# A change to a kernel

A Trainium2 kernel in Tile for eight cores. Each change is traced through the code before it is run; then its result is given, and at the end why.

## The inputs

From the reference program:

~~~python
D_MODEL = 1024
BATCH = 1
SEQ = 256
DEPTH = 2
CTX_LEN = 256
GRID_W = 64
ROPE_DIM = 32
ROPE_BASE = 10000.0
DA_HEADS = 6
DA_QK = ROPE_DIM
DA_V = 2 * DA_QK
NA_HEADS = 6
NA_DIM = 64
NA_KH = 8
NA_KW = 16
MLA_HEADS = 4
MLA_Q_RANK = 256
MLA_KV_RANK = 128
MLA_NOPE = 64
MLA_ROPE = ROPE_DIM
MLA_V = 64
MIX_WIDTH = DA_HEADS * DA_V + NA_HEADS * NA_DIM + MLA_HEADS * MLA_V
SPLITS = (DA_HEADS * 2 * DA_QK, DA_HEADS * 2 * DA_QK, DA_HEADS * DA_V,
          NA_HEADS * NA_DIM, NA_HEADS * NA_DIM, NA_HEADS * NA_DIM,
          MLA_Q_RANK, MLA_KV_RANK, MLA_ROPE)
W_IN_COLS = sum(SPLITS)
SPLIT_POINTS = tuple(int(v) for v in np.cumsum(SPLITS)[:-1])
DA_SCALE = DA_QK ** -0.5
NA_SCALE = NA_DIM ** -0.5
MLA_SCALE = (MLA_NOPE + MLA_ROPE) ** -0.5
D_FF = 2816
CONV_W = 3
Q_BLOCK = 128
LN_EPS = 1e-6
NEG_INF = -1e30
DEEPNORM_ALPHA = (2 * DEPTH) ** 0.25
DEEPNORM_BETA = (8 * DEPTH) ** -0.25
kernel_name = "hybrid_diffmla_natten_convffn_dit"
~~~

The reference program's inputs, by name, type and shape, before any split over the cores:

~~~text
x: bfloat16 [1, 256, 1024]
c: bfloat16 [1, 1024]
ctx: bfloat16 [1, 256, 1024]
c_ctx: bfloat16 [1024]
w_ada: bfloat16 [2, 1024, 6144]
b_ada: bfloat16 [2, 6144]
w_in: bfloat16 [2, 1024, 2720]
lam_q1: bfloat16 [2, 32]
lam_k1: bfloat16 [2, 32]
lam_q2: bfloat16 [2, 32]
lam_k2: bfloat16 [2, 32]
diff_norm_w: bfloat16 [2, 64]
na_rpb: bfloat16 [2, 6, 15, 31]
mla_q_norm_w: bfloat16 [2, 256]
mla_kv_norm_w: bfloat16 [2, 128]
w_uq: bfloat16 [2, 256, 384]
w_ukv: bfloat16 [2, 128, 512]
w_out: bfloat16 [2, 1024, 1024]
ln1_g: bfloat16 [2, 1024]
ln1_b: bfloat16 [2, 1024]
w_up: bfloat16 [2, 1024, 5632]
conv_w: bfloat16 [2, 3, 5632]
conv_b: bfloat16 [2, 5632]
w_down: bfloat16 [2, 2816, 1024]
ln2_g: bfloat16 [2, 1024]
ln2_b: bfloat16 [2, 1024]
~~~

## The kernel

This version passes the check below. Parts that the changes do not touch are left out, as marked.

~~~python
import math
import numpy as np
import ml_dtypes
import concourse.bass as bass
from concourse import mybir
A = mybir.AluOpType
AF = mybir.ActivationFunctionType
AX = mybir.AxisListType
BF = mybir.dt.bfloat16
H = mybir.dt.float16
FR = mybir.dt.float32r
F32 = mybir.dt.float32
ALL = ("core_a", "core_b", "hbm")
GROUPS = [list(range(8))]
L = 2
ALPHA = (2 * L) ** 0.25
EPS = 1e-6
DA_SCALE = 32 ** -0.5
MLA_SCALE = 96 ** -0.5
def input_shard_spec():
    return {
        "x": (None, ALL, None),
# ... lines 23 to 29 left out
    ident = np.eye(128)
# ... lines 31 to 36 left out
    perm = np.zeros((128, 128))
# ... lines 38 to 73 left out
def kernel(tc, ins, outs):
# ... lines 75 to 80 left out
    pid = nc.partition_id()
# ... lines 82 to 84 left out
    V, S, G, P, SY = nc.vector, nc.scalar, nc.gpsimd, nc.tensor, nc.sync
    with tc.sbuf_pool(name="sb", bufs=1) as sb, tc.psum_pool(name="ps", bufs=8) as pp:
        cnt = [0]
        def T(shape, dt, name, **kw):
            cnt[0] += 1
            return sb.tile(shape, dt, name=f"{name}_{cnt[0]}", **kw)
        def PS(dt=F32, cols=512):
            cnt[0] += 1
            return pp.tile([128, cols], dt, name=f"ps_{cnt[0]}", tag="b")
# ... lines 94 to 97 left out
        SY.dma_start(out=blkt[:], in_=cf_d[:, 576:704])
        blk = blkt[:]
        cb = T([128, 512], BF, "cb")
        SY.dma_start(out=cb[:], in_=cb_d[:, :])
        ident, rot, perm, ones = (cb[:, i * 128:(i + 1) * 128] for i in range(4))
# ... lines 103 to 108 left out
        wada, win, wout, wup, wdn = {}, {}, {}, {}, {}
        def load_ada(l):
            wada[l] = T([128, 8, 768], BF, "wada", tag="wada", bufs=1)
            src = ins["w_ada"][l].rearrange("(k p) c -> p k c", p=128)
            for h in range(4):
                SY.dma_start(out=wada[l][:, 2 * h:2 * h + 2, :], in_=src[:, 2 * h:2 * h + 2, :])
# ... lines 115 to 118 left out
        brow = T([12, 128], BF, "brow")
        S.dma_start(out=brow[:], in_=ins["b_ada"].rearrange("l (i p) -> (l i) p", p=128))
        bsel = T([12, 48], BF, "bsel")
        S.dma_start(out=bsel[:], in_=z_d[0:12, 127:175])
        wuq, wuqr, wukv, gcat, wml = {}, {}, {}, {}, {}
        rp0 = T([32, L, 15], BF, "rp0")
        rp = T([32, 2, L, 2, 4], BF, "rp")
# ... lines 126 to 129 left out
        pair = nc.s_assert_within(is_7, 0, 1)
        def load_attn(l):
            w = ins["w_in"][l]
            wml[l] = T([128, 8, 448], BF, "wml")
            SY.dma_start(out=wml[l][:, :, 0:416], in_=w[:, 2304:2720].rearrange("(k p) c -> p k c", p=128))
            gcat[l] = T([128, 3], BF, "gcat")
            SY.dma_start(out=gcat[l][:, 0:2], in_=ins["mla_q_norm_w"][l, :].rearrange("(k p) -> p k", p=128))
            SY.dma_start(out=gcat[l][:, 2:3], in_=ins["mla_kv_norm_w"][l, :].unsqueeze(1))
            win[l] = T([128, 8, 384], BF, "win")
            for dst, seg in enumerate((0, 3, 1, 4, 2, 5)):
                SY.dma_start(out=win[l][:, :, dst * 64:dst * 64 + 64], in_=w[:, bass.ds(head * 64 + seg * 384, 64)].rearrange("(k p) c -> p k c", p=128))
            wuq[l] = T([128, 2, 192], BF, "wuq")
            wukv[l] = T([128, 256], BF, "wukv")
            SY.dma_start(out=wuq[l][:], in_=ins["w_uq"][l, :, bass.ds(pair * 192, 192)].rearrange("(k p) c -> p k c", p=128))
            SY.dma_start(out=wukv[l][:], in_=ins["w_ukv"][l, :, bass.ds(pair * 256, 256)])
        def rot_cols(l):
            src = wml[l][:, :, 384:416].rearrange("p k (x h d) -> p k x h d", h=2, d=8)
            dst = wml[l][:, :, 416:448].rearrange("p k (x h d) -> p k x h d", h=2, d=8)
            G.tensor_scalar(out=dst[:, :, :, 0, :], in0=src[:, :, :, 1, :], scalar1=-1.0, scalar2=None, op0=A.mult)
            G.tensor_copy(out=dst[:, :, :, 1, :], in_=src[:, :, :, 0, :])
            wuqr[l] = T([128, 2, 2, 32], BF, "wuqr")
            for c in range(2):
                src = wuq[l][:, c, :].rearrange("p (a m) -> p a m", a=2)[:, :, 64:96].rearrange("p a (x h d) -> p a x h d", h=2, d=8)
                dst = wuqr[l][:, c].rearrange("p a (x h d) -> p a x h d", h=2, d=8)
                G.tensor_scalar(out=dst[:, :, :, 0, :], in0=src[:, :, :, 1, :], scalar1=-1.0, scalar2=None, op0=A.mult)
                G.tensor_copy(out=dst[:, :, :, 1, :], in_=src[:, :, :, 0, :])
        load_attn(0)
        SY.dma_start(out=zc[:], in_=z_d[:, 0:127])
        for ll in range(L):
            SY.dma_start(out=rp0[0:31, ll, :], in_=ins["na_rpb"][ll, bass.ds(head, 1), :, :].rearrange("o r d -> d (o r)"))
        lamt = T([128, 4, L, 32], BF, "lamt")
# ... lines 161 to 163 left out
        SY.dma_start(out=dnw[:], in_=ins["diff_norm_w"][:, :].rearrange("l d -> d l"))
        lnp, conv = {}, {}
        def load_ln(l, nms):
            for nm in nms:
                t = T([128, 256], BF, nm)
                SY.dma_start(out=t[:], in_=ins[nm][l].rearrange("(j f) -> j f", f=256).unsqueeze(1).broadcast_to([4, 32, 256]))
                lnp[l, nm] = t
        def load_out(l):
            wout[l] = T([128, 8, 1024], BF, "wout", tag="wout", bufs=1)
            src = ins["w_out"][l]
            SY.dma_start(out=wout[l][0:64, 0:6, :], in_=src[0:384, :].rearrange("(r p) c -> p r c", p=64))
            SY.dma_start(out=wout[l][64:128, 0:6, :], in_=src[384:768, :].rearrange("(r p) c -> p r c", p=64))
            SY.dma_start(out=wout[l][:, 6:8, :], in_=src[768:1024, :].rearrange("(r p) c -> p r c", p=128))
        def load_conv(l):
            conv[l] = T([4, 704], BF, "conv")
            SY.dma_start(out=conv[l][0:3, :].rearrange("p (h c) -> p h c", h=2), in_=ins["conv_w"][l].rearrange("r (h c) -> r h c", h=2)[:, :, bass.ds(pid * 352, 352)])
            SY.dma_start(out=conv[l][3:4, :].rearrange("p (h c) -> p h c", h=2), in_=ins["conv_b"][l:l + 1].rearrange("r (h c) -> r h c", h=2)[:, :, bass.ds(pid * 352, 352)])
        def load_ffn(l):
            wup[l] = T([128, 8, 704], BF, "wup", tag="wup", bufs=1)
            for h in range(2):
                SY.dma_start(out=wup[l][:, :, h * 352:h * 352 + 352],
                             in_=ins["w_up"][l, :, bass.ds(pid * 352 + h * 2816, 352)].rearrange("(k p) c -> p k c", p=128))
            wdn[l] = T([128, 3, 1024], BF, "wdn", tag="wdn", bufs=1)
            SY.dma_start(out=wdn[l][:, 0:2, :], in_=ins["w_down"][l, 0:256, :].rearrange("(k p) c -> p k c", p=128))
            SY.dma_start(out=wdn[l][0:96, 2, :], in_=ins["w_down"][l, 256:352, :])
        load_conv(0)
        load_conv(1)
        SY.dma_start(out=cf[:], in_=cf_d[:, 0:576])
# ... lines 192 to 194 left out
        V.tensor_copy(out=idh[:], in_=ident)
        idf = T([128, 128], F32, "idf")
        V.tensor_copy(out=idf[:], in_=ident)
# ... lines 198 to 209 left out
        V.tensor_copy(out=blkr[:], in_=blk)
        sel = T([128, 32], F32, "sel")
        V.tensor_scalar(out=sel[:], in0=blk[:, 0:32], scalar1=1024.0, scalar2=None, op0=A.mult)
        lsnd = {}
# ... lines 214 to 217 left out
        V.tensor_scalar(out=nblk[:], in0=blk, scalar1=-1.0, scalar2=None, op0=A.mult)
# ... lines 219 to 222 left out
        kall = T([128, 2, 512], H, "kall")
        kal2 = T([128, 2, 512], H, "kal2")
# ... lines 225 to 230 left out
        V.tensor_scalar(out=chf[:], in0=pc[:, 0:16], scalar1=0.5, scalar2=None, op0=A.mult)
        silf = T([128, 16], F32, "silf")
        V.scalar_tensor_tensor(out=silf[:], in0=cth[:], scalar=1.0, in1=chf[:], op0=A.add, op1=A.mult)
        sil = T([128, 2, 2, 8], H, "sil")
        sv = silf[:].rearrange("p (c k) -> p c k", c=2)
        V.tensor_copy(out=sil[:, :, 0, :], in_=sv)
        V.tensor_tensor(out=sil[:, :, 1, :], in0=sv, in1=sil[:, :, 0, :], op=A.subtract)
        ada, adab = {}, {}
        def ada_layer(l):
            pa = PS()
            P.matmul(pa[:, 0:24], lhsT=brow[:, :], rhs=bsel[:, l * 24:l * 24 + 24], start=True, stop=False)
            for i in range(6):
                o = pa[:, 4 * i:4 * i + 4]
                for k in range(8):
                    P.matmul(o, lhsT=wada[l][:, k, i * 128:i * 128 + 128], rhs=sil[:, :, :, k].rearrange("p c h -> p (c h)"), start=False, stop=(i == 5 and k == 7))
            snd = T([128, 12], F32, "adas")
            V.tensor_reduce(out=snd[:], in_=pa[:, 0:24].rearrange("p (a h) -> p a h", h=2), op=A.add, axis=AX.X)
            rcv = T([128, 8, 12], F32, "adar")
            with tc.collective(replica_groups=GROUPS, shared_outs=[rcv[:]], sems=1, stream="a") as cc:
                inc = cc.remote_dma_broadcast_einops(rcv[:], snd[:], remote_sem=cc.sems[0], repeat="R p f -> S p R f")
                cc.wait_inc(cc.sems[0], inc, acquire=[rcv[:]])
            a = T([128, 48, 2], F32, "ada")
            V.tensor_copy(out=a[:].rearrange("p g c -> p (g c)"), in_=rcv[:].rearrange("p r f -> p (r f)"))
            for v in (1, 4):
                V.tensor_scalar(out=a[:, v * 8:v * 8 + 8, :], in0=a[:, v * 8:v * 8 + 8, :], scalar1=1.0, scalar2=None, op0=A.add)
            ab = T([128, 48, 2], H, "adab")
            V.tensor_copy(out=ab[:], in_=a[:])
            ada[l], adab[l] = a, ab
        gate = {}
        def make_gate(l, v, s):
            pg = PS()
            ci = 0 if s == "x" else 1
            for k in range(8):
                j, h = k // 2, k % 2
                P.matmul(pg[j * 32:j * 32 + 32, h * 128:h * 128 + 128],
                         lhsT=adab[l][:, v * 8 + k, ci:ci + 1].to_broadcast([128, 32]), rhs=ident, start=True, stop=True)
            g = T([128, 256], BF, "gate")
            S.copy(out=g[:], in_=pg[:, 0:256])
            gate[l, v, s] = g
        def together(*gens):
            gens = list(gens)
            while gens:
                for g in list(gens):
                    try:
                        next(g)
                    except StopIteration:
                        gens.remove(g)
# ... lines 278 to 287 left out
        def norm_T(z, mean, rstd):
# ... lines 289 to 291 left out
            for h in range(2):
                P.transpose(pt[:, h * 128:h * 128 + 128], n[:, h * 128:h * 128 + 128], idf[:])
            return pt
        def ag(snd, stream, name):
            rcv = T([128, 8, 256], BF, name, tag="yr", bufs=1)
            with tc.collective(replica_groups=GROUPS, shared_outs=[rcv[:]], sems=1, stream=stream) as cc:
                inc = cc.remote_dma_broadcast_einops(rcv[:], snd[:], remote_sem=cc.sems[0], repeat="R p f -> S p R f")
                cc.wait_inc(cc.sems[0], inc, acquire=[rcv[:]])
            return rcv
        def agk(snd, stream, name, nk=8):
            rcv = T([128, nk, 8, 32], H, name, tag=name, bufs=3 if name == "hT" else 2)
            with tc.collective(replica_groups=GROUPS, shared_outs=[rcv[:]], sems=1, stream=stream) as cc:
                inc = cc.remote_dma_broadcast_einops(rcv[:], snd[:].rearrange("p (k t) -> p k t", t=32), remote_sem=cc.sems[0], repeat="R p k t -> S p k R t")
                cc.wait_inc(cc.sems[0], inc, acquire=[rcv[:]])
            return rcv[:].rearrange("p k r t -> p k (r t)")
        def vecs(l, v, s):
            ci = 0 if s == "x" else 1
            a = ada[l][:, v * 8:v * 8 + 8, ci]
            return a.rearrange("p (j h) -> p h j", h=2)
        def mod_send(pt, l, vsh, s, stream, lo):
            sc = vecs(l, vsh + 1, s).unsqueeze(3).broadcast_to([128, 2, 4, 32])
            sh = vecs(l, vsh, s).unsqueeze(3).broadcast_to([128, 2, 4, 32])
            t = T([128, 2, 4, 32], F32, "modt", tag="modt", bufs=2)
            V.tensor_tensor(out=t[:], in0=pt[:, 0:256].rearrange("p (h j t) -> p h j t", h=2, j=4), in1=sc, op=A.mult)
            if not lo:
                h = T([128, 256], H, "hsnd")
                V.tensor_tensor(out=h[:].rearrange("p (h j t) -> p h j t", h=2, j=4), in0=t[:], in1=sh, op=A.add)
                hT[s] = agk(h, stream, "hT")
                return
            V.tensor_tensor(out=t[:], in0=t[:], in1=sh, op=A.add)
            tf = t[:].rearrange("p h j t -> p (h j t)")
            h = T([128, 256], H, "hsnd")
            V.tensor_copy(out=h[:], in_=tf)
            hl = T([128, 256], H, "hlsnd")
            hT[s] = agk(h, stream, "hT")
            V.tensor_tensor(out=hl[:], in0=tf, in1=h[:], op=A.subtract)
            hsl[s] = (h, hl)
        hsl = {}
        def latents(l, s):
            h, hl = hsl[s]
            pl = PS()
            for step in range(4):
                hx, half = (h, hl)[step // 2], step % 2
                for g in range(4):
                    i = half * 4 + g
                    P.matmul(pl[g * 32:g * 32 + 32, 0:448], lhsT=hx[:, i * 32:i * 32 + 32], rhs=wml[l][:, 2 * g + half, :], start=(step == 0), stop=(step == 3))
            yield
            pr = T([128, 384], FR, "partr", tag="partr", bufs=1)
            S.copy(out=pr[:], in_=pl[:, 0:384])
            part = T([128, 448], F32, "part", tag="part", bufs=2)
            V.tensor_copy(out=part[:], in_=pl[:, 0:448])
            p2 = PS()
            P.matmul(p2[:, 0:384], lhsT=blkr[:], rhs=pr[:], start=True, stop=True)
            yield
            ss = T([128, 2], F32, "lss", tag="lss", bufs=2)
            sq = T([128, 256], F32, "lsq", tag="pt1", bufs=3)
            S.activation(out=sq[:], in_=p2[:, 0:256], func=AF.Square, scale=1024.0 / 16.0, accum_out=ss[:, 0:1])
            S.activation(out=sq[:, 0:128], in_=p2[:, 256:384], func=AF.Square, scale=1024.0 / math.sqrt(128.0), accum_out=ss[:, 1:2])
            rs = T([128, 2], F32, "rs", tag="rs", bufs=4)
            V.tensor_scalar(out=ss[:], in0=ss[:], scalar1=EPS, scalar2=None, op0=A.add)
            G.tensor_tensor(out=rs[:], in0=ss[:], in1=mhalf[:], op=A.pow)
            yield
            D = T([128, 2, 32], F32, "lD", tag="lD", bufs=2)
            V.tensor_tensor(out=D[:], in0=sel[:].unsqueeze(1).broadcast_to([128, 2, 32]), in1=rs[:].unsqueeze(2).broadcast_to([128, 2, 32]), op=A.mult)
            pq = PS()
            for c in range(2 if s == "x" else 1):
                P.matmul(pq[64:96, 96 + c * 32:128 + c * 32], lhsT=part[:, 384 + c * 32:416 + c * 32], rhs=sel[:], start=True, stop=True)
            for c in range(3):
                P.matmul(pq[:, c * 32:c * 32 + 32], lhsT=part[:, c * 128:c * 128 + 128], rhs=D[:, c // 2, :], start=True, stop=True)
            yield
            t = lsnd[s]
            cs = T([128, 3, 32], F32, "lcs", tag="lcs", bufs=2)
            V.tensor_tensor(out=cs[:], in0=pq[:, 0:96].rearrange("p (c t) -> p c t", c=3), in1=gcat[l][:].unsqueeze(2).broadcast_to([128, 3, 32]), op=A.mult)
            if s == "x":
                kk = T([128, 2, 32], F32, "lkk", tag="lkk", bufs=2)
                V.tensor_tensor(out=kk[64:96], in0=pq[64:96, 96:160].rearrange("p (c t) -> p c t", c=2), in1=csown[64:96], op=A.mult)
                V.tensor_copy(out=t[:, 0:3, :], in_=cs[:])
                V.tensor_tensor(out=t[64:96, 6, :], in0=kk[64:96, 0, :], in1=kk[64:96, 1, :], op=A.add)
            else:
                V.tensor_copy(out=t[:, 0:3, :], in_=cs[:])
                V.tensor_copy(out=t[64:96, 6, :], in_=pq[64:96, 96:128])
            S.copy(out=t[96:128, 6, :], in_=t[64:96, 6, :])
            V.tensor_tensor(out=t[:, 3:6, :], in0=cs[:], in1=t[:, 0:3, :], op=A.subtract)
            hL[s] = agk(t[:].rearrange("p k t -> p (k t)"), s + "l", "hL", 7)
            yield
        KK = [(h, j) for h in range(2) for j in range(4)]
        hT, hL = {}, {}
        pts = {}
        def norm0(s):
# ... lines 381 to 387 left out
            pts[s] = norm_T(xraw[s][:], mean, rstd)
            yield
        together(norm0("c"), norm0("x"))
        rot_cols(0)
        ada_layer(0)
        for s in "cx":
            mod_send(pts[s], 0, 0, s, s, True)
        together(latents(0, "c"), latents(0, "x"))
        gt = T([1, 8], H, "gt")
        gd = SY.dma_start(out=gt[0:1, 0:8], in_=hL["x"][0:1, 0, 0:8])
        with tc.issue_after(gd.ins):
            load_out(0)
            load_ln(0, ("ln1_g", "ln1_b"))
            load_ffn(0)
            load_ln(0, ("ln2_g", "ln2_b"))
            load_ada(1)
            load_attn(1)
            load_ln(1, ("ln1_g", "ln1_b", "ln2_g", "ln2_b"))
        lprod = T([128, 2, L, 32], F32, "lprod")
        V.tensor_tensor(out=lprod[:, 0], in0=lamt[:, 0], in1=lamt[:, 1], op=A.mult)
        V.tensor_tensor(out=lprod[:, 1], in0=lamt[:, 2], in1=lamt[:, 3], op=A.mult)
        lsum = T([128, 2, L], F32, "lsum")
        V.tensor_reduce(out=lsum[:], in_=lprod[:], op=A.add, axis=AX.X)
        lexp = T([128, 2, L], F32, "lexp")
        S.activation(out=lexp[:], in_=lsum[:], func=AF.Exp)
        nlam = T([128, L], F32, "nlam")
        V.tensor_tensor(out=nlam[:], in0=lexp[:, 1, :], in1=lexp[:, 0, :], op=A.subtract)
# ... lines 415 to 420 left out
        CH = [(0, 128), (128, 128), (256, 96)]
        dg, cvb = {}, {}
        def conv_prep(l):
            pcv = PS()
            for i, (o, n) in enumerate(CH):
                for h in range(2):
                    c = (i * 2 + h) * 4
                    P.matmul(pcv[0:n, c:c + 4], lhsT=conv[l][0:4, h * 352 + o:h * 352 + o + n], rhs=ident[0:4, 0:4], start=True, stop=True)
            cw = T([128, 6, 4], F32, "cw")
            V.memset(cw[:], 0.0)
            V.tensor_copy(out=cw[:, 0:4, :], in_=pcv[:, 0:16].rearrange("p (a b) -> p a b", b=4))
            V.tensor_copy(out=cw[0:96, 4:6, :], in_=pcv[0:96, 16:24].rearrange("p (a b) -> p a b", b=4))
            hb = T([128, 6], F32, "hb")
            V.tensor_scalar(out=hb[:], in0=cw[:, :, 3], scalar1=0.5, scalar2=None, op0=A.mult)
            cvb[l] = (cw, hb)
            d = T([128, 6, 3, 128], BF, "dg")
            for i in range(6):
                for t in range(3):
                    V.tensor_scalar(out=d[:, i, t, :], in0=ident, scalar1=cw[:, i, t:t + 1], scalar2=None, op0=A.mult)
            dg[l] = d
        def units(qks, nk, scale, biases):
            return [dict(qk=qk, nk=nk, scale=sc, bias=b) for qk, sc, b in zip(qks, scale, biases)]
        def scores(u):
            qk, nk, bias = u["qk"], u["nk"], u["bias"]
            dm = T([128, 2, 128], FR, "dm", tag="dm", bufs=4)
            n2 = len(qk) - 1
            ms = []
            for qt in range(2):
                ps = PS()
                for n, (q, k) in enumerate(qk):
                    P.matmul(ps[:, 0:nk], lhsT=q[:, qt * 128:qt * 128 + 128], rhs=k[:, 0:nk], start=(n == 0), stop=(n == n2 and bias is None))
                if bias is not None:
                    P.matmul(ps[:, 256:512], lhsT=ident, rhs=bias[:, qt, :], start=False, stop=True)
                m = T([128, 1], F32, "m", tag="m", bufs=8)
                V.tensor_reduce(out=m[:], in_=ps[:, 0:nk], op=A.max, axis=AX.X)
                ms.append(m)
            for qt in range(2):
                V.tensor_scalar(out=dm[:, qt, :], in0=ident, scalar1=ms[qt][:], scalar2=-1.0, op0=A.mult, op1=A.mult)
            u["dm"] = dm
# ... lines 460 to 475 left out
        def values(u, po, i, vs):
            nt = u["nk"] // 128
            for qt in range(2):
                for kt in range(nt):
                    P.matmul(po[:, qt, i, 0:65], lhsT=u["pt"][:, kt, qt * 128:qt * 128 + 128], rhs=va[:, kt, vs, 0:65], start=(kt == 0), stop=(kt == nt - 1))
        def to_mix(mt, mix, scale):
            pt = PS(H)
            for qt in range(2):
# ... lines 484 to 486 left out
            else:
                V.tensor_scalar(out=mix[:], in0=pt[:, 0:256], scalar1=scale, scalar2=None, op0=A.mult)
        def run_units(us, vss):
            po = PS()
            pv = po[:, 0:2 * len(us) * 66].rearrange("p (q u d) -> p q u d", q=2, d=66)
# ... lines 492 to 500 left out
        def rhs_of(h, i):
            return h[:, i, :]
        def proj_a(l, s, want_q):
            h = hT[s]
            w = win[l]
            ks = 256 if s == "x" else 0
            pqk = PS()
            if want_q:
                for i, (hh, j) in enumerate(KK):
                    P.matmul(pqk[:, 0:256], lhsT=w[:, 2 * j + hh, 0:128], rhs=rhs_of(h, i), start=(i == 0), stop=(i == 7))
            for i, (hh, j) in enumerate(KK):
                P.matmul(pqk[:, 256:512], lhsT=w[:, 2 * j + hh, 128:256], rhs=rhs_of(h, i), start=(i == 0), stop=(i == 7))
            pv = PS()
            for tt in range(2):
                for i, (hh, j) in enumerate(KK):
                    P.matmul(pv[:, tt * 128:tt * 128 + 128], lhsT=h[:, i, tt * 128:tt * 128 + 128],
                             rhs=w[:, 2 * j + hh, 256:384], start=(i == 0), stop=(i == 7))
            pvv = pv[:, 0:256].rearrange("p (a b) -> p a b", a=2)
            kt0 = ks // 128
            S.copy(out=va[:, kt0:kt0 + 2, :, 0:64], in_=pvv.rearrange("p a (u d) -> p a u d", u=2))
            if s == "c":
                V.tensor_copy(out=kall[:, 0, 0:256], in_=pqk[:, 256:512])
                if want_q:
                    S.copy(out=qz[s, 0][0:32, :], in_=pqk[0:32, 0:256])
                    V.tensor_copy(out=qz[s, 1][32:64, :], in_=pqk[32:64, 0:256])
                    S.activation(out=qz[s, 2][64:128, :], in_=pqk[64:128, 0:256], func=AF.Copy, scale=0.125)
            else:
                raw = T([64, 512], H, "raw", tag="raw", bufs=1)
                S.copy(out=raw[:], in_=pqk[0:64, :])
                S.activation(out=qz[s, 2][64:128, :], in_=pqk[64:128, 0:256], func=AF.Copy, scale=0.125)
                S.copy(out=kall[64:128, 0, 256:512], in_=pqk[64:128, 256:512])
                pr = PS()
                P.matmul(pr[0:64, :], lhsT=rot[0:64, 0:64], rhs=raw[:], start=True, stop=True)
                t1 = T([64, 512], F32, "t1", tag="t1", bufs=1)
                t2 = T([64, 512], F32, "t2", tag="t2", bufs=1)
                c2 = cos[0:64, :].unsqueeze(1).broadcast_to([64, 2, 256])
                s2 = sin[0:64, :].unsqueeze(1).broadcast_to([64, 2, 256])
                V.tensor_tensor(out=t1[:].rearrange("p (a b) -> p a b", a=2), in0=pqk[0:64, :].rearrange("p (a b) -> p a b", a=2), in1=c2, op=A.mult)
                V.tensor_tensor(out=t2[:].rearrange("p (a b) -> p a b", a=2), in0=pr[0:64, :].rearrange("p (a b) -> p a b", a=2), in1=s2, op=A.mult)
                V.tensor_tensor(out=qz[s, 0][0:32, :], in0=t1[0:32, 0:256], in1=t2[0:32, 0:256], op=A.add)
                V.tensor_tensor(out=qz[s, 1][32:64, :], in0=t1[32:64, 0:256], in1=t2[32:64, 0:256], op=A.add)
                V.tensor_tensor(out=kall[0:64, 0, 256:512], in0=t1[:, 256:512], in1=t2[:, 256:512], op=A.add)
        def scores_a(l, s):
            nk = 512 if s == "x" else 256
            k = kall[:, 0, :]
            us = units([[(qz[s, i][:], k)] for i in range(3)], nk, (DA_SCALE, DA_SCALE, 1.0),
                       (None, None, Bt[:, l] if s == "x" else None))
            for u in us:
                scores(u)
            return us
        def finish_a(l, us, mix):
            pv, rec = run_units(us, (0, 0, 1))
            V.tensor_scalar(out=rec[:, :, 1], in0=rec[:, :, 1], scalar1=nlam[:, l:l + 1], scalar2=None, op0=A.mult)
            a = T([128, 2, 2, 64], F32, "a1", tag="a1", bufs=2)
            V.tensor_tensor(out=a[:], in0=pv[:, :, 0:2, 0:64], in1=rec[:, :, 0:2].unsqueeze(3).broadcast_to([128, 2, 2, 64]), op=A.mult)
            d = T([128, 2, 64], F32, "a2", tag="a2", bufs=2)
            V.tensor_tensor(out=d[:], in0=a[:, :, 0, :], in1=a[:, :, 1, :], op=A.add)
            sq = T([128, 2, 64], F32, "sqa", tag="sqa", bufs=1)
            ss = T([128, 2], F32, "ssa", tag="ssa", bufs=2)
            for qt in range(2):
                S.activation(out=sq[:, qt, :], in_=d[:, qt, :], func=AF.Square, scale=0.125, accum_out=ss[:, qt:qt + 1])
            mt = T([128, 2, 128], H, "mt", tag="mt", bufs=2)
            V.tensor_tensor(out=mt[:, :, 64:128], in0=pv[:, :, 2, 0:64], in1=rec[:, :, 2:3].broadcast_to([128, 2, 64]), op=A.mult)
            rs = T([128, 2], F32, "rs", tag="rs", bufs=4)
            V.tensor_scalar(out=ss[:], in0=ss[:], scalar1=EPS, scalar2=None, op0=A.add)
            G.tensor_tensor(out=rs[:], in0=ss[:], in1=mhalf[:], op=A.pow)
            V.tensor_tensor(out=mt[:, :, 0:64], in0=d[:], in1=rs[:].unsqueeze(2).broadcast_to([128, 2, 64]), op=A.mult)
            to_mix(mt, mix, dnf[:, l:l + 1])
        def split2(dst_hi, dst_lo, src):
            S.copy(out=dst_hi, in_=src)
            V.tensor_tensor(out=dst_lo, in0=src, in1=dst_hi, op=A.subtract)
        def proj_b(l, s, want_q):
            lat = hL[s]
            ks = 256 if s == "x" else 0
            pkn = PS()
            for a in range(2):
                for n in range(2):
                    P.matmul(pkn[0:64, a * 256:a * 256 + 256], lhsT=wukv[l][:, a * 128:a * 128 + 64], rhs=lat[:, 2 + 3 * n, :], start=(n == 0), stop=(n == 1))
            if want_q:
                pqh = PS()
                for a in range(2):
                    for n in range(2):
                        for c in range(2):
                            P.matmul(pqh[0:96, a * 256:a * 256 + 256], lhsT=wuq[l][:, c, a * 96:a * 96 + 96], rhs=lat[:, c + 3 * n, :],
                                     start=(n == 0 and c == 0), stop=(n == 1 and c == 1))
                if s == "x":
                    pqr = PS()
                    for a in range(2):
                        for n in range(2):
                            for c in range(2):
                                P.matmul(pqr[64:96, a * 256:a * 256 + 256], lhsT=wuqr[l][:, c, a, :], rhs=lat[:, c + 3 * n, :],
                                         start=(n == 0 and c == 0), stop=(n == 1 and c == 1))
            pv = PS()
            wv = wukv[l][:].rearrange("p (a b) -> p a b", a=2)[:, :, 64:128]
            for tt in range(2):
                P.matmul(pv[:, tt * 128:tt * 128 + 128], lhsT=lat[:, 2, tt * 128:tt * 128 + 128], rhs=wv, start=True, stop=True)
            pk2 = pkn[0:64, :].rearrange("p (a b) -> p a b", a=2)
            split2(kall[0:64, :, ks:ks + 256], kal2[0:64, :, ks:ks + 256], pk2)
            G.tensor_copy(out=kall[64:128, :, ks:ks + 256], in_=kall[0:64, :, ks:ks + 256])
            G.tensor_copy(out=kal2[64:128, :, ks:ks + 256], in_=lat[64:128, 6:7, :].broadcast_to([64, 2, 256]))
            pvv = pv[:, 0:256].rearrange("p (a b) -> p a b", a=2)
            kt0 = ks // 128
            if want_q:
                q1 = T([128, 2, 256], H, "q1", tag="q1", bufs=2)
                q2 = T([128, 2, 256], H, "q2", tag="q2", bufs=2)
                pq2 = pqh[:, :].rearrange("p (a b) -> p a b", a=2)
                if s == "c":
                    split2(q2[64:96], q2[96:128], pq2[64:96])
                else:
                    t1 = T([128, 2, 256], F32, "t1b", tag="t1", bufs=1)
                    t2 = T([128, 2, 256], F32, "t2b", tag="t2", bufs=1)
                    c2 = cos[64:96, :].unsqueeze(1).broadcast_to([32, 2, 256])
                    s2 = sin[64:96, :].unsqueeze(1).broadcast_to([32, 2, 256])
                    V.tensor_tensor(out=t1[64:96], in0=pq2[64:96], in1=c2, op=A.mult)
                    V.tensor_tensor(out=t2[64:96], in0=pqr[64:96, :].rearrange("p (a b) -> p a b", a=2), in1=s2, op=A.mult)
                    V.tensor_tensor(out=t1[64:96], in0=t1[64:96], in1=t2[64:96], op=A.add)
                    split2(q2[64:96], q2[96:128], t1[64:96])
                split2(q1[0:64], q1[64:128], pq2[0:64])
                G.tensor_copy(out=q2[0:64], in_=q1[0:64])
            S.copy(out=va[:, kt0:kt0 + 2, :, 0:64], in_=pvv.rearrange("p a (u d) -> p a u d", u=2))
            if want_q:
                return q1, q2
        def scores_b(l, s, qs):
            nk = 512 if s == "x" else 256
            us = units([[(qs[0][:, a, :], kall[:, a, :]), (qs[1][:, a, :], kal2[:, a, :])] for a in range(2)], nk, (MLA_SCALE,) * 2, (None,) * 2)
            for u in us:
                scores(u)
            return us
        def finish_b(l, us, mix):
            pv, rec = run_units(us, (0, 1))
            mt = T([128, 2, 128], H, "mt", tag="mt", bufs=2)
            V.tensor_tensor(out=mt[:].rearrange("p q (u d) -> p q u d", u=2), in0=pv[:, :, :, 0:64], in1=rec[:].unsqueeze(3).broadcast_to([128, 2, 2, 64]), op=A.mult)
            to_mix(mt, mix, None)
        def prep_a():
            for rq in range(2):
                for qt in range(2):
                    r0 = 7 - (2 * qt + rq)
                    V.tensor_copy(out=rp[0:31, rq, :, qt, :], in_=rp0[0:31, :, r0:r0 + 4])
            for hf in range(2):
                pb = PS()
                for c in range(32):
                    ck = hf * 32 + c
                    for rq in range(2):
                        P.matmul(pb[rq * 64:rq * 64 + 64, c * 16:c * 16 + 16], lhsT=zc[0:31, 63 - ck:127 - ck],
                                 rhs=rp[0:31, rq].rearrange("p l q r -> p (l q r)"), start=True, stop=True)
                o = Bt[:].rearrange("p l q (r c) -> p (l q r) c", c=64)[:, :, hf * 32:hf * 32 + 32]
                V.tensor_tensor(out=o, in0=pb[:, :].rearrange("p (c s) -> p s c", s=16),
                                in1=mask[:, hf * 32:hf * 32 + 32].unsqueeze(1).broadcast_to([128, 16, 32]), op=A.add)
        def post(l, nm, py, s, xin, out_d):
            g, lg, lb = gate[l, 2 if nm == "ln1" else 5, s], lnp[l, nm + "_g"], lnp[l, nm + "_b"]
            t = T([128, 256], F32, "pt1", tag="pt1", bufs=3)
            V.tensor_tensor(out=t[:], in0=py, in1=g[:], op=A.mult)
            z = T([128, 256], F32, "pz", tag="pz", bufs=3)
            st = T([128, 4], F32, "pst")
            V.scalar_tensor_tensor(out=z[:], in0=xin, scalar=ALPHA, in1=t[:], op0=A.mult, op1=A.add, accum_out=st[:, 0:1])
            S.activation(out=t[:], in_=z[:], func=AF.Square, accum_out=st[:, 1:2])
            yield
            mean, rstd = ln_stats(st)
            V.scalar_tensor_tensor(out=z[:], in0=z[:], scalar=mean, in1=lg[:], op0=A.subtract, op1=A.mult)
            yield
            xo = T([128, 256], F32, "xo", tag="xo", bufs=4)
            V.scalar_tensor_tensor(out=xo[:], in0=z[:], scalar=rstd, in1=lb[:], op0=A.mult, op1=A.add, accum_out=st[:, 2:3])
            out_d[s] = xo
            if nm == "ln2" and l == L - 1:
                return
            S.activation(out=t[:], in_=xo[:], func=AF.Square, accum_out=st[:, 3:4])
            yield
            mean, rstd = ln_stats(st[:, 2:4])
            yield
            pt = norm_T(xo[:], mean, rstd)
            yield
            if nm == "ln1":
                mod_send(pt, l, 3, s, s, False)
            else:
                mod_send(pt, l + 1, 0, s, s, True)
                yield
                yield from latents(l + 1, s)
            yield
        def out_proj(l, s, mix):
            rcv = T([128, 8, 32], H, "mixr")
            with tc.collective(replica_groups=GROUPS, shared_outs=[rcv[:]], sems=1, stream=s) as cc:
                inc = cc.remote_dma_broadcast_einops(rcv[:], mix[:].rearrange("p (s t) -> p s t", t=32), remote_sem=cc.sems[0], rearrange="R p S f -> S p R f")
                cc.wait_inc(cc.sems[0], inc, acquire=[rcv[:]])
            py = PS()
            for r in range(8):
                for j in range(4):
                    P.matmul(py[j * 32:j * 32 + 32, 0:256], lhsT=rcv[:, r, :], rhs=wout[l][:, r, j * 256:j * 256 + 256], start=(r == 0), stop=(r == 7))
            return py
        def ffn(l, s):
            h = hT[s]
            cw, hb = cvb[l]
            hid = T([128, 3, 2, 128], H, "hid", tag="hid", bufs=2)
            for i, (o, n) in enumerate(CH):
                pu = PS()
                for gv in range(2):
                    for ii, (hh, j) in enumerate(KK):
                        c = gv * 352 + o
                        P.matmul(pu[0:n, gv * 256:gv * 256 + 256], lhsT=wup[l][:, 2 * j + hh, c:c + n], rhs=rhs_of(h, ii), start=(ii == 0), stop=(ii == 7))
                u = T([128, 2, 256], H, "u", tag="u", bufs=3)
                V.tensor_copy(out=u[0:n].rearrange("p a b -> p (a b)"), in_=pu[0:n, :])
                pc2 = PS()
                for gv in range(2):
                    D = dg[l][0:n, 2 * i + gv, :, 0:n]
                    b = gv * 256
                    P.matmul(pc2[0:n, b:b + 256], lhsT=D[:, 1, :], rhs=u[0:n, gv, :], start=True, stop=False)
                    P.matmul(pc2[0:n, b + 1:b + 256], lhsT=D[:, 0, :], rhs=u[0:n, gv, 0:255], start=False, stop=False)
                    P.matmul(pc2[0:n, b:b + 255], lhsT=D[:, 2, :], rhs=u[0:n, gv, 1:256], start=False, stop=True)
                th = T([128, 256], F32, "th", tag="th", bufs=2)
                gb = T([128, 256], F32, "gb", tag="gb", bufs=2)
                S.activation(out=th[0:n, :], in_=pc2[0:n, 0:256], func=AF.Tanh, scale=0.5, bias=hb[0:n, 2 * i:2 * i + 1])
                S.activation(out=gb[0:n, :], in_=pc2[0:n, 0:256], func=AF.Identity, scale=0.5, bias=hb[0:n, 2 * i:2 * i + 1])
                V.scalar_tensor_tensor(out=gb[0:n, :], in0=th[0:n, :], scalar=1.0, in1=gb[0:n, :], op0=A.add, op1=A.mult)
                for b in range(2):
                    V.scalar_tensor_tensor(out=hid[0:n, i, b, :].rearrange("p (r t) -> p r t", t=16),
                                           in0=pc2[0:n, 256:512].rearrange("p (r t) -> p r t", t=32)[:, :, b * 16:b * 16 + 16],
                                           scalar=cw[0:n, 2 * i + 1, 3:4],
                                           in1=gb[0:n, :].rearrange("p (r t) -> p r t", t=32)[:, :, b * 16:b * 16 + 16], op0=A.add, op1=A.mult)
            ysnd = T([128, 2, 1024], H, "ysnd", tag="ysnd", bufs=1)
            for b in range(2):
                for hf in range(2):
                    py = PS()
                    for i, (o, n) in enumerate(CH):
                        P.matmul(py[:, :], lhsT=hid[0:n, i, b, :], rhs=wdn[l][0:n, i, hf * 512:hf * 512 + 512], start=(i == 0), stop=(i == 2))
                    if hf == 0:
                        S.copy(out=ysnd[:, b, 0:512], in_=py[:, :])
                    else:
                        V.tensor_copy(out=ysnd[:, b, 512:1024], in_=py[:, :])
            rcv = T([128, 8, 256], H, "yr", tag="yr", bufs=1)
            with tc.collective(replica_groups=GROUPS, shared_outs=[rcv[:]], sems=1, stream=s) as cc:
                inc = cc.remote_dma_broadcast_einops(rcv[:], ysnd[:].rearrange("p a b -> p (a b)"), remote_sem=cc.sems[0],
                                                     rearrange="R (S t) (c f) -> S (t c) R f", sizes=dict(c=8, f=256, t=16))
                cc.wait_inc(cc.sems[0], inc, acquire=[rcv[:]])
            ps = PS()
            for r in range(8):
                P.matmul(ps[:, 0:256], lhsT=perm, rhs=rcv[:, r, :], start=(r == 0), stop=(r == 7))
            return ps
        res = {s: xraw[s] for s in "xc"}
        for l in range(L):
            streams = "cx" if l == 0 else "x"
            mix = {s: T([128, 256], H, "mix") for s in streams}
            if l == 0:
                conv_prep(0)
                for s in "cx":
                    make_gate(0, 2, s)
                prep_a()
            with tc.If(pid < 6) as arm:
                if l == 0:
                    proj_a(l, "c", True)
                    uc = scores_a(l, "c")
                    proj_a(l, "x", True)
                    finish_a(l, uc, mix["c"])
                else:
                    proj_a(l, "c", False)
                    proj_a(l, "x", True)
                finish_a(l, scores_a(l, "x"), mix["x"])
            with arm.Else():
                if l == 0:
                    qc = proj_b(l, "c", True)
                    uc = scores_b(l, "c", qc)
                    qs = proj_b(l, "x", True)
                    finish_b(l, uc, mix["c"])
                else:
                    proj_b(l, "c", False)
                    qs = proj_b(l, "x", True)
                finish_b(l, scores_b(l, "x", qs), mix["x"])
            if l == 0:
                for s in "cx":
                    make_gate(0, 5, s)
                ada_layer(1)
                conv_prep(1)
                make_gate(1, 2, "x")
                make_gate(1, 5, "x")
                rot_cols(1)
                load_out(1)
                load_ffn(1)
            x1 = {}
            py = {s: out_proj(l, s, mix[s]) for s in streams}
            together(*[post(l, "ln1", py[s][:, 0:256], s, res[s][:], x1) for s in streams])
            nres = {}
            for s in streams:
                ps = ffn(l, s)
                for _ in post(l, "ln2", ps[:, 0:256], s, x1[s][:], nres):
                    pass
            res = nres
        fin = T([128, 256], BF, "fin")
        V.tensor_copy(out=fin[:], in_=res["x"][:])
        fr = ag(fin, "x", "fr")
        for j in range(4):
            SY.dma_start(out=out[0, :, j * 256:j * 256 + 256].rearrange("(r t) f -> t r f", t=32), in_=fr[j * 32:j * 32 + 32])
~~~

## The check

Each version is built for the chip and then run in the instruction-level simulator with its race detector on. The run must end, and the outputs must be finite and agree with the reference within bounds. A version can fail by a data race, a semaphore race, a deadlock, NaN or inf, wrong values, a read of memory that it has not written, or a refusal by the build. The simulator fills memory that was never written with NaN and refuses most reads of bytes that still belong to an earlier tile. Tile gives a tile its slot at its first write; tiles of one tag take their slots in the order in which the code first writes them, while other ready work may be reordered; a deadlock over slots is found when the kernel is built. The race detector takes semaphore waits and drains, with what follows from them, as order. Queue order serves between TensorE's matmuls and transposes, except in the row-tile case below; on another engine it does not order a compute instruction's write after an earlier compute instruction's read, whatever the distance. It also counts as data races, when nothing orders them, two engines on one PSUM bank and 32-partition quadrant, reads included; two matmuls from different row tiles of one tiling mode into one bank and quadrant; and two Pool instructions in which different Q7 cores both read or both write the same 16 partitions, the cores being counted from each operand's start partition. A wait on an engine's compute instruction covers its earlier compute instructions. Most reads of SBUF or PSUM bytes last written under another tensor's name are refused, padding included.

## Change 1, to the kernel above

~~~diff
--- before.py
+++ after.py
@@ -145,7 +145,7 @@
         def rot_cols(l):
             src = wml[l][:, :, 384:416].rearrange("p k (x h d) -> p k x h d", h=2, d=8)
             dst = wml[l][:, :, 416:448].rearrange("p k (x h d) -> p k x h d", h=2, d=8)
-            G.tensor_scalar(out=dst[:, :, :, 0, :], in0=src[:, :, :, 1, :], scalar1=-1.0, scalar2=None, op0=A.mult)
+            pin(G.tensor_scalar(out=dst[:, :, :, 0, :], in0=src[:, :, :, 1, :], scalar1=-1.0, scalar2=None, op0=A.mult))
             G.tensor_copy(out=dst[:, :, :, 1, :], in_=src[:, :, :, 0, :])
             wuqr[l] = T([128, 2, 2, 32], BF, "wuqr")
             for c in range(2):
@@ -238,7 +238,7 @@
         ada, adab = {}, {}
         def ada_layer(l):
             pa = PS()
-            P.matmul(pa[:, 0:24], lhsT=brow[:, :], rhs=bsel[:, l * 24:l * 24 + 24], start=True, stop=False)
+            (pin if l else id)(P.matmul(pa[:, 0:24], lhsT=brow[:, :], rhs=bsel[:, l * 24:l * 24 + 24], start=True, stop=False))
             for i in range(6):
                 o = pa[:, 4 * i:4 * i + 4]
                 for k in range(8):
@@ -262,11 +262,14 @@
             ci = 0 if s == "x" else 1
             for k in range(8):
                 j, h = k // 2, k % 2
-                P.matmul(pg[j * 32:j * 32 + 32, h * 128:h * 128 + 128],
-                         lhsT=adab[l][:, v * 8 + k, ci:ci + 1].to_broadcast([128, 32]), rhs=ident, start=True, stop=True)
+                m = P.matmul(pg[j * 32:j * 32 + 32, h * 128:h * 128 + 128],
+                             lhsT=adab[l][:, v * 8 + k, ci:ci + 1].to_broadcast([128, 32]), rhs=ident, start=True, stop=True)
+                if k == 0:
+                    pin(m)
             g = T([128, 256], BF, "gate")
             S.copy(out=g[:], in_=pg[:, 0:256])
             gate[l, v, s] = g
+        pin = tc.keep_in_program_order
         def together(*gens):
             gens = list(gens)
             while gens:
@@ -372,8 +375,9 @@
                 V.tensor_copy(out=t[64:96, 6, :], in_=pq[64:96, 96:128])
             S.copy(out=t[96:128, 6, :], in_=t[64:96, 6, :])
             V.tensor_tensor(out=t[:, 3:6, :], in0=cs[:], in1=t[:, 0:3, :], op=A.subtract)
-            hL[s] = agk(t[:].rearrange("p k t -> p (k t)"), s + "l", "hL", 7)
-            yield
+            yield
+        def send_latents(s):
+            hL[s] = agk(lsnd[s][:].rearrange("p k t -> p (k t)"), s + "l", "hL", 7)
         KK = [(h, j) for h in range(2) for j in range(4)]
         hT, hL = {}, {}
         pts = {}
@@ -392,19 +396,19 @@
         ada_layer(0)
         for s in "cx":
             mod_send(pts[s], 0, 0, s, s, True)
-        together(latents(0, "c"), latents(0, "x"))
-        gt = T([1, 8], H, "gt")
-        gd = SY.dma_start(out=gt[0:1, 0:8], in_=hL["x"][0:1, 0, 0:8])
-        with tc.issue_after(gd.ins):
-            load_out(0)
-            load_ln(0, ("ln1_g", "ln1_b"))
-            load_ffn(0)
-            load_ln(0, ("ln2_g", "ln2_b"))
-            load_ada(1)
-            load_attn(1)
-            load_ln(1, ("ln1_g", "ln1_b", "ln2_g", "ln2_b"))
+        def load_rest():
+            gt = T([1, 8], H, "gt")
+            gd = SY.dma_start(out=gt[0:1, 0:8], in_=hL["x"][0:1, 0, 0:8])
+            with tc.issue_after(gd.ins):
+                load_out(0)
+                load_ln(0, ("ln1_g", "ln1_b"))
+                load_ffn(0)
+                load_ln(0, ("ln2_g", "ln2_b"))
+                load_ada(1)
+                load_attn(1)
+                load_ln(1, ("ln1_g", "ln1_b", "ln2_g", "ln2_b"))
         lprod = T([128, 2, L, 32], F32, "lprod")
-        V.tensor_tensor(out=lprod[:, 0], in0=lamt[:, 0], in1=lamt[:, 1], op=A.mult)
+        pin(V.tensor_tensor(out=lprod[:, 0], in0=lamt[:, 0], in1=lamt[:, 1], op=A.mult))
         V.tensor_tensor(out=lprod[:, 1], in0=lamt[:, 2], in1=lamt[:, 3], op=A.mult)
         lsum = T([128, 2, L], F32, "lsum")
         V.tensor_reduce(out=lsum[:], in_=lprod[:], op=A.add, axis=AX.X)
@@ -427,7 +431,7 @@
                     c = (i * 2 + h) * 4
                     P.matmul(pcv[0:n, c:c + 4], lhsT=conv[l][0:4, h * 352 + o:h * 352 + o + n], rhs=ident[0:4, 0:4], start=True, stop=True)
             cw = T([128, 6, 4], F32, "cw")
-            V.memset(cw[:], 0.0)
+            pin(V.memset(cw[:], 0.0))
             V.tensor_copy(out=cw[:, 0:4, :], in_=pcv[:, 0:16].rearrange("p (a b) -> p a b", b=4))
             V.tensor_copy(out=cw[0:96, 4:6, :], in_=pcv[0:96, 16:24].rearrange("p (a b) -> p a b", b=4))
             hb = T([128, 6], F32, "hb")
@@ -441,7 +445,7 @@
         def units(qks, nk, scale, biases):
             return [dict(qk=qk, nk=nk, scale=sc, bias=b) for qk, sc, b in zip(qks, scale, biases)]
         def scores(u):
-            qk, nk, bias = u["qk"], u["nk"], u["bias"]
+            qk, nk, bias = u["qk"][:1], u["nk"], u["bias"]
             dm = T([128, 2, 128], FR, "dm", tag="dm", bufs=4)
             n2 = len(qk) - 1
             ms = []
@@ -595,9 +599,9 @@
             for tt in range(2):
                 P.matmul(pv[:, tt * 128:tt * 128 + 128], lhsT=lat[:, 2, tt * 128:tt * 128 + 128], rhs=wv, start=True, stop=True)
             pk2 = pkn[0:64, :].rearrange("p (a b) -> p a b", a=2)
-            split2(kall[0:64, :, ks:ks + 256], kal2[0:64, :, ks:ks + 256], pk2)
-            G.tensor_copy(out=kall[64:128, :, ks:ks + 256], in_=kall[0:64, :, ks:ks + 256])
-            G.tensor_copy(out=kal2[64:128, :, ks:ks + 256], in_=lat[64:128, 6:7, :].broadcast_to([64, 2, 256]))
+            split2(kall[0:64, :, ks:ks + 256], kal2[64:128, :, ks:ks + 256], pk2)
+            G.tensor_copy(out=kal2[0:64, :, ks:ks + 256], in_=kall[0:64, :, ks:ks + 256])
+            G.tensor_copy(out=kall[64:128, :, ks:ks + 256], in_=lat[64:128, 6:7, :].broadcast_to([64, 2, 256]))
             pvv = pv[:, 0:256].rearrange("p (a b) -> p a b", a=2)
             kt0 = ks // 128
             if want_q:
@@ -605,7 +609,7 @@
                 q2 = T([128, 2, 256], H, "q2", tag="q2", bufs=2)
                 pq2 = pqh[:, :].rearrange("p (a b) -> p a b", a=2)
                 if s == "c":
-                    split2(q2[64:96], q2[96:128], pq2[64:96])
+                    split2(q1[64:96], q1[96:128], pq2[64:96])
                 else:
                     t1 = T([128, 2, 256], F32, "t1b", tag="t1", bufs=1)
                     t2 = T([128, 2, 256], F32, "t2b", tag="t2", bufs=1)
@@ -614,9 +618,9 @@
                     V.tensor_tensor(out=t1[64:96], in0=pq2[64:96], in1=c2, op=A.mult)
                     V.tensor_tensor(out=t2[64:96], in0=pqr[64:96, :].rearrange("p (a b) -> p a b", a=2), in1=s2, op=A.mult)
                     V.tensor_tensor(out=t1[64:96], in0=t1[64:96], in1=t2[64:96], op=A.add)
-                    split2(q2[64:96], q2[96:128], t1[64:96])
-                split2(q1[0:64], q1[64:128], pq2[0:64])
-                G.tensor_copy(out=q2[0:64], in_=q1[0:64])
+                    split2(q1[64:96], q1[96:128], t1[64:96])
+                split2(q1[0:64], q2[0:64], pq2[0:64])
+                G.tensor_copy(out=q2[64:128], in_=q1[0:64])
             S.copy(out=va[:, kt0:kt0 + 2, :, 0:64], in_=pvv.rearrange("p a (u d) -> p a u d", u=2))
             if want_q:
                 return q1, q2
@@ -635,7 +639,7 @@
             for rq in range(2):
                 for qt in range(2):
                     r0 = 7 - (2 * qt + rq)
-                    V.tensor_copy(out=rp[0:31, rq, :, qt, :], in_=rp0[0:31, :, r0:r0 + 4])
+                    pin(V.tensor_copy(out=rp[0:31, rq, :, qt, :], in_=rp0[0:31, :, r0:r0 + 4]))
             for hf in range(2):
                 pb = PS()
                 for c in range(32):
@@ -673,8 +677,6 @@
                 mod_send(pt, l, 3, s, s, False)
             else:
                 mod_send(pt, l + 1, 0, s, s, True)
-                yield
-                yield from latents(l + 1, s)
             yield
         def out_proj(l, s, mix):
             rcv = T([128, 8, 32], H, "mixr")
@@ -730,57 +732,58 @@
                 inc = cc.remote_dma_broadcast_einops(rcv[:], ysnd[:].rearrange("p a b -> p (a b)"), remote_sem=cc.sems[0],
                                                      rearrange="R (S t) (c f) -> S (t c) R f", sizes=dict(c=8, f=256, t=16))
                 cc.wait_inc(cc.sems[0], inc, acquire=[rcv[:]])
+            return rcv
+        def ffn_sum(rcv):
             ps = PS()
             for r in range(8):
-                P.matmul(ps[:, 0:256], lhsT=perm, rhs=rcv[:, r, :], start=(r == 0), stop=(r == 7))
+                m = P.matmul(ps[:, 0:256], lhsT=perm, rhs=rcv[:, r, :], start=(r == 0), stop=(r == 7))
+                if r == 0:
+                    pin(m)
             return ps
         res = {s: xraw[s] for s in "xc"}
         for l in range(L):
             streams = "cx" if l == 0 else "x"
             mix = {s: T([128, 256], H, "mix") for s in streams}
+            with tc.If(pid < 6) as arm:
+                together(latents(l, "c"), latents(l, "x"))
+                proj_a(l, "c", l == 0)
+                proj_a(l, "x", True)
+            with arm.Else():
+                together(latents(l, "c"), latents(l, "x"))
+            for s in "cx":
+                send_latents(s)
             if l == 0:
+                load_rest()
+                prep_a()
                 conv_prep(0)
-                for s in "cx":
-                    make_gate(0, 2, s)
-                prep_a()
+                for v in (2, 5):
+                    for s in "cx":
+                        make_gate(0, v, s)
             with tc.If(pid < 6) as arm:
-                if l == 0:
-                    proj_a(l, "c", True)
-                    uc = scores_a(l, "c")
-                    proj_a(l, "x", True)
-                    finish_a(l, uc, mix["c"])
-                else:
-                    proj_a(l, "c", False)
-                    proj_a(l, "x", True)
-                finish_a(l, scores_a(l, "x"), mix["x"])
+                us = {s: scores_a(l, s) for s in streams}
+                for s in streams:
+                    finish_a(l, us[s], mix[s])
             with arm.Else():
-                if l == 0:
-                    qc = proj_b(l, "c", True)
-                    uc = scores_b(l, "c", qc)
-                    qs = proj_b(l, "x", True)
-                    finish_b(l, uc, mix["c"])
-                else:
-                    proj_b(l, "c", False)
-                    qs = proj_b(l, "x", True)
-                finish_b(l, scores_b(l, "x", qs), mix["x"])
-            if l == 0:
-                for s in "cx":
-                    make_gate(0, 5, s)
-                ada_layer(1)
-                conv_prep(1)
-                make_gate(1, 2, "x")
-                make_gate(1, 5, "x")
-                rot_cols(1)
-                load_out(1)
-                load_ffn(1)
+                qs = {s: proj_b(l, s, s in streams) for s in "cx"}
+                us = {s: scores_b(l, s, qs[s]) for s in streams}
+                for s in streams:
+                    finish_b(l, us[s], mix[s])
             x1 = {}
             py = {s: out_proj(l, s, mix[s]) for s in streams}
             together(*[post(l, "ln1", py[s][:, 0:256], s, res[s][:], x1) for s in streams])
+            if l == 0:
+                load_out(1)
+                load_ffn(1)
+            rcv = {s: ffn(l, s) for s in streams}
+            if l == 0:
+                ada_layer(1)
+                conv_prep(1)
+                for v in (2, 5):
+                    make_gate(1, v, "x")
+                rot_cols(1)
             nres = {}
-            for s in streams:
-                ps = ffn(l, s)
-                for _ in post(l, "ln2", ps[:, 0:256], s, x1[s][:], nres):
-                    pass
+            ps = {s: ffn_sum(rcv[s]) for s in streams}
+            together(*[post(l, "ln2", ps[s][:, 0:256], s, x1[s][:], nres) for s in streams])
             res = nres
         fin = T([128, 256], BF, "fin")
         V.tensor_copy(out=fin[:], in_=res["x"][:])
~~~

### Trace

1. The hunks in order.
   - `rot_cols`, `ada_layer` (l=1 only), `make_gate` (k=0), `lprod`, the `cw` memset, the `rp` copies and `ffn_sum` (r=0): an instruction is wrapped in `pin = tc.keep_in_program_order`.
   - `latents` loses its exchange; `send_latents(s)` does it from `lsnd[s]` into tag "hL".
   - `load_rest` wraps the late loads.
   - `scores` takes `u["qk"][:1]`.
   - `proj_b` permutes rows of `kall`, `kal2`, `q1`, `q2`.
   - `post` no longer runs `latents`.
   - `ffn` returns `rcv` (tag "yr", bufs=1); `ffn_sum` makes the matmuls.
   - The layer loop puts `latents` and `proj_a` in a first `If`, then sends, then attention for both streams, then `ffn` for both, then layer 1 preparation.

2. Names. `pin` is assigned after some of the bodies that use it, but before the first call, `rot_cols(0)`. The closures therefore resolve. Whether the method accepts what `P.matmul` returns is not visible.

3. Does `latents` read something not yet written? For l=0, `hsl[s]` comes from `mod_send(..., True)`, `wml[0]` and `gcat[0]` from `load_attn(0)`, and columns 416:448 from `rot_cols(0)`. For l=1, `post` "ln2" of layer 0 runs for both streams and sets `hsl`, and `rot_cols(1)` follows `load_attn(1)`. Both arms call `latents`, so each core fills its own `lsnd[s]` whichever way the branch goes. The exchange stays outside the `If`, so all eight cores send. `load_rest` reads `hL["x"]` after `send_latents("x")`.

4. Slots inside `latents`. In `together`, c and x alternate: "part", "lss", "lD", "lcs" have 2 slots for two generators; "partr" has 1, and the c tile is released by the `p2` matmul before x needs it; "pt1" has 3 and "rs" 4. Nothing there waits on itself.

5. The new row layout in `proj_b`. `kall[0:64]` is k-hi, and `kall[64:128]` is the rotary key from `lat[64:128, 6:7]`. `kal2[0:64]` is a copy of k-hi, and `kal2[64:128]` is k-lo. `q1[0:64]` is q-hi, `q1[64:96]` rope-hi, `q1[96:128]` rope-lo. `q2[0:64]` is q-lo and `q2[64:128]` q-hi. Pair 0 gives qhi·khi + (ropehi+ropelo)·kr; pair 1 gives qlo·khi + qhi·klo. Together they are the same terms as before (qhi·khi, qlo·khi, qhi·klo, rope). All 128 rows of each of the four tiles are written before a matmul reads them.

6. Operand legality there. `split2(kall[0:64], kal2[64:128], pk2)` subtracts with one PSUM input and one SBUF input, both at partition 0, and writes at 64. The t1 case has two SBUF inputs, both starting at 64, so the Trainium skill's warning on VectorE inputs from different quadrants does not apply. The Pool copies read and write SBUF only. Core 0 takes q1 0-15 and writes q2 64-79.

7. Does `[:1]` change values? `scores` only computes the row maximum `m` and `dm` = -m·ident. The first pair differs from the full score by the lo terms, about 2^-11 of the nope part. The exponentials are formed in `probs`, left out, from `u`, whose `u["qk"]` still holds both pairs: the slice is local to `scores`. If `probs` uses both, an approximate maximum cancels between numerator and denominator. If it does not, the loss is fp16 rounding. With one pair, n2 = 0, so start and stop fall on the same matmul when there is no bias; with bias the identity matmul stops the group.

8. "dm" has 4 slots; `scores_a` for c then x makes 6 tiles before any `finish_a`. Can the fifth first write be met? dm5 needs dm1 released, which happens when `run_units` of c reads it (body left out). Does anything in c's finish wait on dm5? The 12 score banks are first written before c's finish banks, but each is freed by its `tensor_reduce`. "m" has 8 slots: m1 to m8 are freed by dm1 to dm4, m9 and m10 wait with dm5, and m11 and m12 fit. All 12 banks drain without dm5, so c's finish proceeds and frees dm1. No printed instruction in this block is pinned. The MLA arm makes exactly 4.

9. `proj_a` for both streams before scores: `qz` is keyed by (s, i); c writes `kall[:, 0, 0:256]` and `va` tiles 0-1, x writes 256:512 and tiles 2-3. These are disjoint. `q1` and `q2` have bufs=2 for two streams.

10. "yr" with one slot: `ffn(0,"c")` and `ffn(0,"x")` both fill it before `ffn_sum("c")`. x's receive waits for `ffn_sum("c")` to read. Does `ffn_sum("c")` wait on x's receive? Its `ps` follows, in tag "b", the banks of `ffn(x)`, `ada_layer(1)`, `conv_prep(1)` and the gates. The `ffn(x)` banks drain into `u`, `th`, `hid` and `ysnd`; `ysnd` (bufs=1) is freed once c has been sent. The gate bank needs `adab[1]`, hence the exchange on stream "a", whose `adar` tile is its own. So x's receive waits behind "a", while "a" needs nothing from x's receive. The TensorE pins point the same way: every earlier TensorE instruction is free of x's receive. A cycle would need stream "a" held behind stream "x"; no printed line states such an order, and the streams are named apart. This stays the tightest spot.

11. Remaining tags. "hT" (3): the sixth tile needs the third freed, by `ffn(c)`, which precedes it. "xo" (4): the fifth needs x1 of c, read by then. `load_out(1)` and `load_ffn(1)` go into single slots after their layer 0 readers drain, and nothing on those readers' paths waits for the loads. Live PSUM is at most `py` or `ps` for two streams plus transients, within 8.

12. Weighing. No certain fault was found. The riskiest new access is the second "yr" tile, closed by `ffn_sum("c")` reading the first without needing the second, provided stream "a" may run ahead of stream "x". Next is the six-deep "dm", closed by the `tensor_reduce` drains. The forecast is a pass, with a build-time deadlock as the main alternative.

Verdict before the run: it passes the check (chance of passing: 66 in 100).

### Result

The version deadlocked.

~~~text
concourse.bass_interp.DeadlockException: Deadlock detected!
Tile yr_355_1775 (needed by I-1776, InstRemoteDMABroadcastHostgenTriggerAnt from kernel.py::731) is waiting for a slot of tag 'yr' of pool 'sb' (bufs=1); all of that tag's slots are held by yr_333_1649.
If the tiles on a line above must be live at the same time, raise bufs= for their tag or give some of them another tag.
Core 0, ins I-1778, InstRemoteDMABroadcastHostgenTriggerAnt from kernel.py::732 deadlocked waiting for instruction I-1776, InstRemoteDMABroadcastHostgenTriggerAnt from kernel.py::731 to complete in instruction I-1778
Core 0, ins I-1779, InstRemoteWaitInc from kernel.py::734 deadlocked waiting for instruction I-1778, InstRemoteDMABroadcastHostgenTriggerAnt from kernel.py::732 to complete in instruction I-1779
Core 0, ins I-1779, InstRemoteWaitInc from kernel.py::734 deadlocked waiting for instruction I-1776, InstRemoteDMABroadcastHostgenTriggerAnt from kernel.py::731 to start in instruction I-1779
Core 0, ins I-1833, InstRemoteDMABroadcastHostgenTriggerAnt from kernel.py::249 deadlocked waiting for instruction I-1776, InstRemoteDMABroadcastHostgenTriggerAnt from kernel.py::731 to start in instruction I-1833
Core 0, ins I-1835, InstRemoteDMABroadcastHostgenTriggerAnt from kernel.py::250 deadlocked waiting for instruction I-1833, InstRemoteDMABroadcastHostgenTriggerAnt from kernel.py::249 to complete in instruction I-1835
Core 0, ins I-1836, InstRemoteWaitInc from kernel.py::251 deadlocked waiting for instruction I-1835, InstRemoteDMABroadcastHostgenTriggerAnt from kernel.py::250 to complete in instruction I-1836
Core 0, ins I-1836, InstRemoteWaitInc from kernel.py::251 deadlocked waiting for instruction I-1833, InstRemoteDMABroadcastHostgenTriggerAnt from kernel.py::249 to start in instruction I-1836
Core 0, ins I-1838, InstTensorCopy from kernel.py::253 deadlocked waiting for instruction I-1836, InstRemoteWaitInc from kernel.py::251 to complete in instruction I-1838
[cut]
~~~

## Trying a fix

Tile yr_355_1775, the receive of ffn(0, "x"), wants the only "yr" slot, held by yr_333_1649 of ffn(0, "c"). Its I-1776 cannot start, and I-1833, the stream "a" broadcast of ada_layer(1), waits for I-1776 to start. So I-1836 and the copy I-1838, which fills the ada tile, never run. make_gate(1) needs adab[1], and its k == 0 matmul is pinned ahead of the pinned first matmul of ffn_sum("c"), the reader that frees yr_333_1649: a cycle. The message is cut before those matmuls. Step 10 cleared it by letting "a" overtake "x". The change put `ada_layer(1)` between both receives and both sums. The c sum has to precede x's receive. Placed there, it needs no second slot of 4096 bytes per partition, and x's FFN matmuls still come before it.

~~~diff
--- before.py
+++ after.py
@@ -689,5 +689,5 @@
                     P.matmul(py[j * 32:j * 32 + 32, 0:256], lhsT=rcv[:, r, :], rhs=wout[l][:, r, j * 256:j * 256 + 256], start=(r == 0), stop=(r == 7))
             return py
-        def ffn(l, s):
+        def ffn(l, s, held, sums):
             h = hT[s]
             cw, hb = cvb[l]
@@ -728,4 +728,6 @@
                     else:
                         V.tensor_copy(out=ysnd[:, b, 512:1024], in_=py[:, :])
+            for q in list(held):
+                sums[q] = ffn_sum(held.pop(q))
             rcv = T([128, 8, 256], H, "yr", tag="yr", bufs=1)
             with tc.collective(replica_groups=GROUPS, shared_outs=[rcv[:]], sems=1, stream=s) as cc:
@@ -775,5 +777,7 @@
                 load_out(1)
                 load_ffn(1)
-            rcv = {s: ffn(l, s) for s in streams}
+            rcv, ps = {}, {}
+            for s in streams:
+                rcv[s] = ffn(l, s, rcv, ps)
             if l == 0:
                 ada_layer(1)
@@ -783,5 +787,5 @@
                 rot_cols(1)
             nres = {}
-            ps = {s: ffn_sum(rcv[s]) for s in streams}
+            ps["x"] = ffn_sum(rcv["x"])
             together(*[post(l, "ln2", ps[s][:, 0:256], s, x1[s][:], nres) for s in streams])
             res = nres
~~~

The c sum needs only c's receive and earlier TensorE work, so it frees "yr" before x's send; then stream "a", the gates and x's sum can follow. The c sum keeps one of 8 PSUM banks through layer 1's preparation, leaving seven for short-lived tiles. SBUF is unchanged. What remains is a fault hidden by the build-time deadlock: the six "dm" tiles, or values and races in the new row layout, with left-out probs unseen. Chance of passing: 77 in 100.

The patched version passed the check.

The pass confirms that summing c before x's tile is first written breaks the cycle with one "yr" slot; it does not show how the left-out lines use `u["qk"]`, and the patched version was not run on a chip. The fault is cured. The two FFN exchanges do not overlap, which the single "yr" slot rules out in any version: x's send waits for c's data and for the reads of c's sum. I-1833 and I-1776, of which the try calls the first the broadcast of stream "a", come from the `with` lines that open the two collectives; the broadcasts written in the code are I-1835 and I-1778. The c sum also no longer follows layer 1's preparation.

## Why change 1 failed

A slot passes on only after the last read of the tile that holds it, so with `bufs=1` a reader must not depend on the next tile of its tag. The "yr" rule comes from `bufs=1` and the order of first writes.

The link between the two collectives comes from the message alone: the instruction that opens the collective of `ada_layer(1)` waited for the one that opens x's to start, although their streams differ. The rest of the path is in the code. The gate's bank and the bank of c's sum share tag "b", so the gate's first matmul must come before the first matmul of c's sum; the pins on those two matmuls name the same order, and removing them alone would not have broken the cycle.

Before the change each call of `ffn` ended with its own `perm` matmuls, and `ada_layer(1)` stood ahead of both calls. c's tile was thus read before x's was wanted, and no gate waited on a collective opened after x's.

On a chip. The build stops while the instructions are being ordered, so no program exists and nothing reaches a chip.

The trace in hindsight. Step 10 reached the right place and set out every link but one. It wrote: "A cycle would need stream "a" held behind stream "x"; no printed line states such an order, and the streams are named apart." That closed a suspicion on the absence of a rule and on two labels, and separate names did not let the later collective pass the earlier one.

The same step also said "every earlier TensorE instruction is free of x's receive". That was false: the pinned gate matmuls read `adab[1]`, which hung on x's collective through stream "a". Its clause that "a" "needs nothing from x's receive" was false for the same reason.

The source order showed the exposure before the run: two fills of a `bufs=1` tag, then a collective whose result the gate matmuls need, and only then, in a later bank of the gates' tag, the read that frees the first fill. Step 12 repeated the proviso about stream "a" and still called the access closed. The "dm" tag of step 8, its other worry, held: the patched version leaves it as it was and passed.

To carry over. When a change splits a receive from its read and places another collective between them, count the live receives against the tag's `bufs`. Do not rely on a different stream name to let the later collective start while an earlier one still waits for a slot.
